# A change to a kernel

A Trainium2 kernel in Tile for eight cores. Each change is traced through the code before it is run; then its result is given, and at the end why.

## The inputs

From the reference program:

~~~python
D_MODEL = 1024
BATCH = 1
SEQ = 1024
DEPTH = 2
N_AB_LAYERS = (DEPTH + 1) // 2
N_C_LAYERS = DEPTH // 2
RG_WIDTH = D_MODEL
RG_BLOCKS = 8
RG_BLOCK_DIM = RG_WIDTH // RG_BLOCKS
RG_CONV = 4
RG_C = 8.0
HG_WIDTH = D_MODEL
HG_HEAD_DIM = 128
HG_HEADS = HG_WIDTH // HG_HEAD_DIM
HG_CHUNK = 64
AB_IN_WIDTH = 2 * RG_WIDTH + 4 * HG_WIDTH
AB_MIX_WIDTH = RG_WIDTH + HG_WIDTH
AB_SPLITS = [RG_WIDTH, 2 * RG_WIDTH, 2 * RG_WIDTH + HG_WIDTH,
             2 * RG_WIDTH + 2 * HG_WIDTH, 2 * RG_WIDTH + 3 * HG_WIDTH]
RW_WIDTH = 2 * D_MODEL
RW_HEAD_DIM = 64
RW_HEADS = RW_WIDTH // RW_HEAD_DIM
RW_LORA = 64
RMS_EPS = 1e-6
GN_EPS = 64e-5
kernel_name = "hybrid_rglru_hgrn2_rwkv7_trunk"
_first_inputs = setup_float32
_narrow_inputs = setup_float32
~~~

The reference program's inputs, by name, type and shape, before any split over the cores:

~~~text
x: bfloat16 [1, 1024, 1024]
ab_norm_g: bfloat16 [1, 1024]
ab_w_in: bfloat16 [1, 1024, 6144]
rg_conv_w: bfloat16 [1, 4, 1024]
rg_conv_b: bfloat16 [1, 1024]
rg_w_a: bfloat16 [1, 8, 128, 128]
rg_b_a: bfloat16 [1, 1024]
rg_w_x: bfloat16 [1, 8, 128, 128]
rg_b_x: bfloat16 [1, 1024]
rg_lambda: bfloat16 [1, 1024]
hg_lb_logits: bfloat16 [2, 1024]
hg_norm_g: bfloat16 [1, 128]
ab_w_out: bfloat16 [1, 2048, 1024]
c_norm_g: bfloat16 [1, 1024]
c_mu: bfloat16 [1, 6, 1024]
c_w_r: bfloat16 [1, 1024, 2048]
c_w_k: bfloat16 [1, 1024, 2048]
c_w_v: bfloat16 [1, 1024, 2048]
c_w_g: bfloat16 [1, 1024, 2048]
c_w0: bfloat16 [1, 2048]
c_w1: bfloat16 [1, 1024, 64]
c_w2: bfloat16 [1, 64, 2048]
c_a0: bfloat16 [1, 2048]
c_a1: bfloat16 [1, 1024, 64]
c_a2: bfloat16 [1, 64, 2048]
c_k_k: bfloat16 [1, 2048]
c_k_a: bfloat16 [1, 2048]
c_r_k: bfloat16 [1, 32, 64]
c_lnx_g: bfloat16 [1, 2048]
c_lnx_b: bfloat16 [1, 2048]
c_w_o: bfloat16 [1, 2048, 1024]
final_g: bfloat16 [1024]
~~~

## The kernel

This version passes the check below. Parts that the changes do not touch are left out, as marked.

~~~python
import math
from contextlib import ExitStack
from concourse import bass, mybir
from concourse import masks as cmasks
from concourse.libnrt import (
    TRN2_NUM_CORES_PER_NODE,
    PhysicalAddress,
    get_dma_mask_from_physical,
    logical_to_physical_core_id,
)
BF = mybir.dt.bfloat16
F32 = mybir.dt.float32
AF = mybir.ActivationFunctionType
OP = mybir.AluOpType
G8 = [list(range(8))]
AX = ("core_a", "core_b", "hbm")
W = 130
NEG = -math.exp(-0.5)
SLOTS = [1, 2, 4, 3, 5, 6, 7]
def input_shard_spec():
    return {
        "rg_conv_w": (None, None, AX),
# ... lines 23 to 43 left out
PA = [
# ... lines 45 to 52 left out
PB = [
# ... lines 54 to 84 left out
def flat_rows(ap, n):
    nd = len(ap.shape)
    f = ap[tuple(slice(None) for _ in range(nd))].flatten()
    return f.rearrange("(r f) -> r f", r=n)
def kernel(tc, ins, outs):
    nc = tc.nc
    V, S, P, T = nc.vector, nc.scalar, nc.gpsimd, nc.tensor
    pid = nc.partition_id()
    E = mybir.EngineType
    CORE3 = {E.Activation, E.DVE, E.PE, E.Pool}
    def mm(out, lhsT, rhs, start=True, stop=True):
        T.matmul(out, lhsT, rhs, start=start, stop=stop, skip_group_check=True)
    def act(out, in_, func, bias=None, scale=1.0, accum_out=None):
        kw = {}
        if bias is not None:
            kw["bias"] = bias
        if accum_out is not None:
            kw["accum_out"] = accum_out
        S.activation(out, in_, func, scale=scale, **kw)
    def ln_exp():
        S.preload_act_table_set("natural_log_exp_and_others")
    def exp_tanh():
        S.preload_act_table_set("exp_and_others")
    def warm(ps, src, n):
        for _ in range(n):
            mm(ps, ident[:], src)
    def flat(x):
        return x.rearrange("p a b -> p (a b)")
    def blk(x):
        return x.rearrange("p (c t) -> p c t", c=8)
    def blk4(x):
        return x.rearrange("p (c t) -> p c t", c=4)
    def a2a(out, in_, pattern, after=None):
        with tc.collective(replica_groups=G8, shared_outs=[out], sems=1) as cc:
            (recv,) = cc.sems
            inc = cc.remote_dma_broadcast_einops(out, in_, remote_sem=recv, **pattern)
            if after is not None:
                after()
            cc.wait_inc(recv, inc, acquire=[out])
    AG = dict(repeat="R p a f -> S p a R f")
    H = [slice(0, 512), slice(512, 1024)]
    HB = [slice(0, 4), slice(4, 8)]
    st_all = ExitStack()
    with st_all:
# ... lines 129 to 135 left out
        ident = cp.tile([128, 128], BF, name="ident")
        prowA = cp.tile([128, 128], BF, name="prowA")
        prowB = cp.tile([128, 128], BF, name="prowB")
        eps = cp.tile([128, 6], F32, name="eps")
        wrk = [wp.tile([128, 8, 256], BF, name=f"wrk{i}") for i in range(3)]
        wrk.append(wg_.tile([128, 8, 256], BF, name="wrk3"))
        lora1 = wp.tile([128, 8, 128], BF, name="lora1")
        lora2 = wp.tile([128, 256], BF, name="lora2")
        wab = wp.tile([128, 2, 128], BF, name="wab")
        wout = wop.tile([128, 16, 1024], BF, name="wout")
        xown = hp.tile([128, 1024], BF, name="xown")
        xh = hp.tile([8, 1024], BF, name="xh")
        esel = hp.tile([8, W], BF, name="esel")
        ish = hp.tile([128, W], BF, name="ish")
        yg = hp.tile([128, 2, 8, W], BF, name="yg")
        DM = hp.tile([128, 32, 128], BF, name="DM")
        DI = {2: 0, 1: 8, 4: 16, 0: 24}
        hT = rp.tile([128, 8, W], BF, name="hT")
        lT = rp.tile([128, 8, 128], BF, name="lT")
        xig = rp.tile([128, 8, 128], BF, name="xig")
        GG = [rp.tile([128, 8], F32, name=f"GG{p}") for p in range(2)]
        hc = rp.tile([128, 16], F32, name="hc")
        m2 = cp.tile([128, 256], BF, name="m2")
        mL = cp.tile([128, 128], BF, name="mL")
        ones = cp.tile([128, 128], BF, name="ones")
        obd = cp.tile([128, 128], BF, name="obd")
        obdh = cp.tile([128, 128], BF, name="obdh")
        cbd = cp.tile([128, 128], BF, name="cbd")
        bdm = cp.tile([128, 2, 128], BF, name="bdm")
        esrc = cp.tile([8, 9], BF, name="esrc")
        PC = {}
# ... lines 167 to 171 left out
        pcols = [cp.tile([128, npar[s_]], F32, name=f"pcol{s_}") for s_ in range(2)]
        def col(name, i=0, n=1):
            s_, o = PC[name]
            return pcols[s_][:, o + i : o + i + n]
        def diag(out, cols, n):
            P.affine_select(
                out=out,
                in_=cols.unsqueeze(2).broadcast_to([128, n, 128]),
                compare_op=OP.is_equal,
                fill=0.0,
                base=0,
                pattern=[[0, n], [-1, 128]],
                channel_multiplier=1,
            )
        lwstk, hpstk = ExitStack(), ExitStack()
        hph = hpstk.enter_context(tc.psum_pool(name="hph", bufs=1))
        with lwstk:
            lw = lwstk.enter_context(tc.sbuf_pool(name="l1w", bufs=1))
            win = [lw.tile([128, 8, 128], BF, name=f"win{j}") for j in range(6)]
            xnT = lw.tile([128, 8, 8, 128], BF, name="xnT")
            def ldw(j):
                nc.sync.dma_start(
                    out=win[j][:],
                    in_=ins["ab_w_in"][0, :, bass.ds(pid * 128 + j * 1024, 128)].rearrange("(k p) f -> p k f", p=128),
                )
# ... lines 197 to 200 left out
            ):
                gbc = xp.tile([128, 1024], BF, name="gbc")
                xn = xp.tile([128, 1024], BF, name="xn")
                xo = xp.tile([128, 8, 128], BF, name="xo")
# ... lines 205 to 229 left out
                ss = xp.tile([128, 1], F32, name="ss")
                rs = xp.tile([128, 1], F32, name="rs")
                junk = xp.tile([128, 1024], BF, name="junk")
# ... lines 233 to 235 left out
                tps = [xps.tile([128, 4, 128], BF, name="xps") for _ in range(2)]
# ... lines 237 to 242 left out
                wps = xps.tile([128, 512], F32, name="wps")
# ... lines 244 to 246 left out
                def later():
                    P.memset(win[1][0:1, 0, 0:1], 0.0)
# ... lines 249 to 273 left out
            hps = [hph.tile([128, 3, W], F32, name=f"hps{i}") for i in range(3)]
            def hview(d):
                return hps[d // 3][:, d % 3, :]
            def hmix(c):
                for d in range(8):
                    for R_ in range(8):
                        mm(hview(d), wout[:, c * 8 + R_, d * 128 : d * 128 + 128], yg[:, c, R_, :], start=False, stop=(R_ == 7 and c == 1))
# ... lines 281 to 284 left out
            ):
                def pt(shape=None, dt=F32):
                    return pp.tile(shape or [128, 512], dt, name="pp")
# ... lines 288 to 290 left out
                dg = lp.tile([128, 4, 128], BF, name="dg")
                diag(dg[:], col("rg_conv_w", 0, 4), 4)
                sc = lp.tile([128, 16], F32, name="sc")
# ... lines 294 to 310 left out
                def proj(j, n):
                    ps = pt()
                    for k in range(8):
                        mm(ps[:], win[j][:, k, :], flat(xnT[:, k])[:, H[n]], start=(k == 0), stop=(k == 7))
                    return ps
# ... lines 316 to 319 left out
                thf = lp.tile([128, 1024], F32, name="thf")
# ... lines 321 to 323 left out
                lf = lp.tile([128, 1024], F32, name="lf")
                ln_exp()
                act(lf[:], thf[:], AF.Ln, scale=sc[:, 8:9], bias=sc[:, 10:11])
                xa = lp.tile([128, 1028], BF, name="xa")
                P.memset(xa[:, 0:4], 0.0)
                ys = lp.tile([128, 2, 8, W], BF, name="ys")
                P.memset(ys[:, :, :, 0:2], 0.0)
                st = lp.tile([128, 8, 128], BF, name="st")
                P.memset(st[:, 0, :], 0.0)
                kf = lp.tile([128, 1024], F32, name="kf")
                cum = lp.tile([128, 1024], F32, name="cum")
# ... lines 335 to 347 left out
                sga = lp.tile([128, 1024], BF, name="sga")
                sgb = lp.tile([128, 1024], BF, name="sgb")
                def silu(dst, n, ps):
                    sg = lp.tile([128, 512], F32, name="sg", tag="sgrr", bufs=2)
                    act(sg[:], ps[:], AF.Tanh, scale=0.5)
                    V.scalar_tensor_tensor(dst[:, H[n]], sg[:], 1.0, ps[:], OP.add, OP.mult)
                xc = lp.tile([128, 1024], BF, name="xc")
# ... lines 355 to 359 left out
                cumn = lp.tile([128, 8, 128], F32, name="cumn")
                cb = blk(cum[:])
                V.tensor_tensor(cumn[:], cb, cb[:, :, 63:64].broadcast_to([128, 8, 128]), OP.subtract)
                gg = lp.tile([128, 8], F32, name="gg")
# ... lines 364 to 366 left out
                thr = lp.tile([128, 1024], F32, name="thr")
                thi = lp.tile([128, 1024], BF, name="thi")
# ... lines 369 to 375 left out
                ep = lp.tile([128, 8, 128], F32, name="ep")
                en = lp.tile([128, 8, 128], F32, name="en")
                tl = lp.tile([128, 1024], F32, name="tl")
                a = lp.tile([128, 1024], F32, name="a", tag="cum")
                asq = lp.tile([128, 1024], F32, name="asq", tag="lf")
                gx = lp.tile([128, 1024], F32, name="gx", tag="thf")
# ... lines 382 to 386 left out
                ki = lp.tile([128, 8, 128], BF, name="ki")
                ke = lp.tile([128, 7, 128], BF, name="ke")
# ... lines 389 to 391 left out
                qd = lp.tile([128, 8, 128], BF, name="qd")
# ... lines 393 to 400 left out
                vn = lp.tile([128, 8, 128], BF, name="vn")
# ... lines 402 to 408 left out
                ken = lp.tile([128, 7, 128], BF, name="ken")
# ... lines 410 to 414 left out
                sT = lp.tile([128, 8, 128], BF, name="sT")
# ... lines 416 to 422 left out
                hsf = lp.tile([128, 1024], F32, name="hsf", tag="lf")
# ... lines 424 to 451 left out
                for c4 in range(2):
                    o2 = lp.tile([128, 512], BF, name="o2", bufs=2)
# ... lines 454 to 456 left out
                    rr = lp.tile([128, 512], F32, name="rr", bufs=2)
# ... lines 458 to 461 left out
                for c4 in range(2):
                    t_ = lp.tile([128, 512], F32, name="t", tag="sgrr", bufs=2)
# ... lines 464 to 472 left out
                V.tensor_copy(ys[:, 1, 1:8, 1:2], ys[:, 1, 0:7, W - 1 : W])
                a2a(yg[:, 1], ys[:, 1], dict(rearrange="R p S f -> S p R f"))
                hmix(0)
        h2stk = ExitStack()
        hq = h2stk.enter_context(tc.sbuf_pool(name="hq", bufs=1, side="right"))
        lo = hq.tile([128, 128], BF, name="lo")
        xi = {i: hq.tile([128, 8, 128], BF, name=f"xi{i}") for i in (3, 0, 2, 1, 4)}
        xi[5] = xig
        vstk, tstk = ExitStack(), ExitStack()
        XV = {}
        with tc.psum_pool(name="ph", bufs=1) as ph, tc.manual_schedule(engines=CORE3):
            V.scalar_tensor_tensor(cbd[:], obd[:], -1.0 / 64, ident[:], OP.mult, OP.add)
            for p in range(2):
                V.tensor_scalar(hc[:, p : p + 1], col("c_w0", p), 0.5, None, OP.mult)
                V.tensor_scalar(hc[:, 2 + p : 3 + p], col("c_a0", p), 0.5, None, OP.mult)
                V.tensor_scalar(hc[:, 4 + p : 5 + p], col("c_k_a", p), 0.5, None, OP.mult)
                V.tensor_scalar(hc[:, 6 + p : 7 + p], col("c_k_a", p), -0.5, 1.0, OP.mult, OP.add)
                V.tensor_scalar(hc[:, 8 + p : 9 + p], col("c_lnx_g", p), 0.5, None, OP.mult)
                V.tensor_scalar(hc[:, 10 + p : 11 + p], col("c_lnx_b", p), 0.5, None, OP.mult)
            sps = ph.tile([128, 256], F32, name="sps")
            h2 = hq.tile([128, 8, W], BF, name="h2")
            hmix(1)
            for i in range(3):
                nd = 3 if i < 2 else 2
                act(h2[:, 3 * i : 3 * i + nd, :], hps[i][:, 0:nd], AF.Square)
            for d in range(8):
                mm(sps[:, 0:W], ones[:], h2[:, d, :], start=(d == 0), stop=(d == 7))
            wps2 = ph.tile([128, 4, 128], F32, name="lerp", bufs=3)
            warm(flat(wps2[:]), wout[:, 0, 0:512], 10)
            rsb = hq.tile([128, W], F32, name="rsb")
            act(rsb[:], sps[:, 0:W], AF.Ln, scale=1.0 / 1024, bias=eps[:, 0:1])
            act(rsb[:], rsb[:], AF.Exp, scale=-0.5)
            exp_tanh()
            u = hq.tile([128, 8, W], BF, name="u")
            dl = hq.tile([128, 8, 128], BF, name="dl")
            for n in range(2):
                for d in range(4 * n, 4 * n + 4):
                    V.scalar_tensor_tensor(u[:, d, :], hview(d), col("c_norm_g", d), rsb[:], OP.mult, OP.mult)
                V.tensor_tensor(dl[:, HB[n]], u[:, HB[n], 1:129], u[:, HB[n], 2:130], OP.subtract)
            def lerp(i, ns=(0, 1)):
                for n in ns:
                    ps = ph.tile([128, 4, 128], F32, name="lerp", bufs=3)
                    for d4 in range(4):
                        d = 4 * n + d4
                        mm(ps[:, d4, :], ident[:], u[:, d, 2:130], start=(d4 == 0), stop=False)
                        mm(ps[:, d4, :], DM[:, DI[i] + d, :], dl[:, d, :], start=False, stop=True)
                    (S.copy if n == 0 else V.tensor_copy)(xi[i][:, HB[n]], ps[:])
            def lerpv(i):
                for d in range(8):
                    V.scalar_tensor_tensor(xi[i][:, d, :], dl[:, d, :], col("c_mu", i * 8 + d), u[:, d, 2:130], OP.mult, OP.add)
            ostk.close()
            vp = vstk.enter_context(tc.sbuf_pool(name="l2v", bufs=1))
            tp = vstk.enter_context(tc.sbuf_pool(name="et", bufs=1))
            vpb = tstk.enter_context(tc.sbuf_pool(name="l2vb", bufs=1))
            tpb = tstk.enter_context(tc.sbuf_pool(name="etb", bufs=1))
            XV[2] = vpb.tile([128, 8, 8, 128], BF, name="xv2")
            XV[0] = vpb.tile([128, 8, 8, 128], BF, name="xv0")
            XV[3] = vp.tile([128, 8, 8, 128], BF, name="xv3")
            with tc.collective(replica_groups=G8, shared_outs=[XV[2][:], lT[:], XV[0][:], XV[3][:]], sems=5) as cc:
                incs = {}
                def send(i, out, in_, pattern):
                    incs[i] = cc.remote_dma_broadcast_einops(out, in_, remote_sem=cc.sems[i], **pattern)
                def recv(i, out):
                    cc.wait_inc(cc.sems[i], incs[i], acquire=[out])
                for n in range(2):
                    lerp(2, (n,))
                    send(n, XV[2][:, HB[n]], xi[2][:, HB[n]], AG)
                lerp(1)
                lerp(4)
                for d in range(8):
                    mm(sps[:, 0:128], lora1[:, d, :], xi[1][:, d, :], start=(d == 0), stop=(d == 7))
                act(lo[0:64, :], sps[0:64, 0:128], AF.Tanh)
                for d in range(8):
                    mm(sps[:, 128:256], lora1[:, d, :], xi[4][:, d, :], start=(d == 0), stop=(d == 7))
                S.copy(lo[64:128, :], sps[64:128, 128:256])
                recv(0, XV[2][:, HB[0]])
                send(2, lT[:], lo[:], dict(repeat="R p f -> S p R f"))
                lerp(0)
                send(3, XV[0][:], xi[0][:], AG)
                for i in range(3):
                    nd = 3 if i < 2 else 2
                    (S.copy if i % 2 == 0 else V.tensor_copy)(hT[:, 3 * i : 3 * i + nd, :], hps[i][:, 0:nd])
                lerpv(3)
                recv(1, XV[2][:, HB[1]])
                send(4, XV[3][:], xi[3][:], AG)
                recv(2, lT[:])
                lerpv(5)
                recv(3, XV[0][:])
                recv(4, XV[3][:])
        hpstk.close()
        h2stk.close()
        hstk.close()
        vgp = st_all.enter_context(tc.sbuf_pool(name="vg", bufs=1, side="right"))
        XV[5] = vgp.tile([128, 8, 8, 128], BF, name="xv5")
        a2a(XV[5][:], xi[5][:], AG)
        el = st_all.enter_context(tc.sbuf_pool(name="el", bufs=1, side="right", reuse_waits="tile"))
        gate = el.tile([128, 2, 1024], BF, name="gate")
        rk = el.tile([128, 2, 1024], BF, name="rk")
        AR = [el.tile([128, 8, 2, 128], BF, name=f"AR{p}") for p in range(2)]
        NB = [el.tile([128, 8, 128], BF, name=f"NB{p}") for p in range(2)]
        KI = [el.tile([128, 8, 128], BF, name=f"KI{p}") for p in range(2)]
        bonv = rk
        VP = el.tile([128, 8, 2, 3, 64], BF, name="VP")
        V.memset(VP[:, :, :, 1, :], 0.0)
        pstk = ExitStack()
        pp = pstk.enter_context(tc.psum_pool(name="pp2", bufs=8))
        pstk.enter_context(tc.manual_schedule(engines=CORE3))
        def proj2(ps, wi, p, xv, n):
            for k in range(8):
                mm(ps[:], wrk[wi][:, k, p * 128 : p * 128 + 128], flat(xv[:, k])[:, H[n]], start=(k == 0), stop=(k == 7))
        def pt2():
            return pp.tile([128, 512], F32, name="pp2")
        kr = [tp.tile([128, 1024], BF, name=f"kr{p}") for p in range(2)]
        ri = [tp.tile([128, 1024], BF, name=f"ri{p}") for p in range(2)]
        kk0 = [tp.tile([128, 1024], BF, name=f"kk0{p}") for p in range(2)]
        tha = [tp.tile([128, 1024], BF, name=f"tha{p}") for p in range(2)]
        Wp = [tp.tile([128, 8, 129], BF, name=f"Wp{p}") for p in range(2)]
        Wn = [tp.tile([128, 8, 128], BF, name=f"Wn{p}") for p in range(2)]
        sss = {}
        order = [(n, p) for n in range(2) for p in range(2)]
        pend = None
        def ssq(item):
            (n_, p_), ksq_ = item
            ps2 = pt2()
            mm(ps2[:], obd[:], ksq_[:])
            sss[(n_, p_)] = ps2
        def kmm(n, p, ks):
            if ks[0] == 0:
                kps[(n, p)] = pt2()
            ps = kps[(n, p)]
            for k in ks:
                mm(ps[:], wrk[0][:, k, p * 128 : p * 128 + 128], flat(XV[2][:, k])[:, H[n]], start=(k == 0), stop=(k == 7))
        def kev(n, p):
            hn = H[n]
            V.tensor_copy(kr[p][:, hn], kps[(n, p)][:])
            V.tensor_scalar(kk0[p][:, hn], kr[p][:, hn], col("c_k_k", p), None, OP.mult)
            ksq = tpb.tile([128, 512], BF, name="ksq", bufs=4)
            V.tensor_tensor(ksq[:], kk0[p][:, hn], kk0[p][:, hn], OP.mult)
            return ((n, p), ksq)
        def rinv(n, p):
            rl = tpb.tile([128, 512], F32, name="rl", bufs=2)
            act(rl[:], sss[(n, p)][:], AF.Ln)
            act(ri[p][:, H[n]], rl[:], AF.Exp, scale=-0.5)
        kps = {}
        lTf = flat(lT[:])
        th = []
        def lora_w():
            for p in range(2):
                t_ = tp.tile([128, 1025], F32, name="th", bufs=2)
                V.memset(t_[:, 0:1], 0.0)
                for n in range(2):
                    ps = pt2()
                    mm(ps[:], lora2[0:64, p * 128 : p * 128 + 128], lTf[0:64, H[n]])
                    act(t_[:, 1 + 512 * n : 513 + 512 * n], ps[:], AF.Tanh, bias=hc[:, p : p + 1], scale=0.5)
                th.append(t_)
        def lora_a():
            for n in range(2):
                for p in range(2):
                    ps = pt2()
                    mm(ps[:], lora2[64:128, p * 128 : p * 128 + 128], lTf[64:128, H[n]])
                    act(tha[p][:, H[n]], ps[:], AF.Tanh, bias=hc[:, 2 + p : 3 + p], scale=0.5)
        def wpart(n, p):
            cum = th[p]
            o_ = 512 * n
            V.tensor_tensor_scan(
                cum[:, o_ + 1 : o_ + 513],
                ones[:, 0:1].broadcast_to([128, 512]),
                cum[:, o_ + 1 : o_ + 513],
                0.0 if n == 0 else cum[:, 512:513],
                OP.add,
                OP.add,
            )
            cb = blk4(cum[:, o_ : o_ + 512])
            mid = cb[:, :, 64:65]
            cn = tp.tile([128, 4, 129], F32, name="cn", bufs=2)
            V.tensor_tensor(cn[:, :, 0:128], cb, mid.broadcast_to([128, 4, 128]), OP.subtract)
            V.tensor_tensor(cn[:, :, 128:129], blk4(cum[:, o_ + 1 : o_ + 513])[:, :, 127:128], mid, OP.subtract)
            ca = blk(cum[:, 0:1024])
            g_ = slice(0, 3) if n == 0 else slice(3, 7)
            g1 = slice(1, 4) if n == 0 else slice(4, 8)
            V.tensor_tensor(GG[p][:, g_].unsqueeze(2), ca[:, g1, 64:65], ca[:, g_, 64:65], OP.subtract)
            act(Wp[p][:, HB[n]], cn[:], AF.Exp, scale=0.5 * NEG)
            act(Wn[p][:, HB[n]], cn[:, :, 1:129], AF.Exp, scale=-0.5 * NEG)
            act(GG[p][:, g_], GG[p][:, g_], AF.Exp, scale=0.5 * NEG)
        def kpart(n, p):
            hn = H[n]
            d_ = {}
            def f1():
                kk = tp.tile([128, 512], BF, name="kk", bufs=2)
                V.scalar_tensor_tensor(kk[:], ri[p][:, hn], 1e12, kk0[p][:, hn], OP.min, OP.mult)
                d_["kk"] = kk
            def f2():
                kk = d_["kk"]
                nb = tp.tile([128, 512], BF, name="nb", bufs=2)
                V.tensor_scalar(nb[:], tha[p][:, hn], -0.5, -0.5, OP.mult, OP.add)
                V.tensor_tensor(nb[:], nb[:], kk[:], OP.mult)
                V.tensor_tensor(NB[p][:, HB[n]], blk4(nb[:]), Wn[p][:, HB[n]], OP.mult)
                V.tensor_tensor(AR[p][:, HB[n], 0, :], blk4(kk[:]), Wp[p][:, HB[n], 0:128], OP.mult)
            def f3():
                kaf = tp.tile([128, 512], BF, name="kaf", bufs=2)
                V.tensor_scalar(kaf[:], tha[p][:, hn], hc[:, 4 + p : 5 + p], hc[:, 6 + p : 7 + p], OP.mult, OP.add)
                V.tensor_tensor(kaf[:], kr[p][:, hn], kaf[:], OP.mult)
                V.tensor_tensor(KI[p][:, HB[n]], blk4(kaf[:]), Wn[p][:, HB[n]], OP.mult)
                d_["kaf"] = kaf
            def f4():
                V.tensor_tensor(rk[:, p, hn], rk[:, p, hn], d_["kaf"][:], OP.mult)
            return [f1, f2, f3, f4]
        def vpart(ps, c):
            for j in range(2):
                for k in range(8):
                    mm(ps[:, j, :], XV[3][:, k, c + j, :], wrk[2][:, k, :], start=(j == 0 and k == 0), stop=(k == 7))
            for j in range(2):
                S.copy(VP[:, c + j, :, 0:3:2, :], ps[:, j, :].rearrange("p (a h v) -> p a h v", a=2, h=2))
        r1 = tp.tile([128, 2, 512], BF, name="r1")
        def rlate(p):
            def f():
                V.tensor_tensor(AR[p][:, 4:8, 1, :], blk4(r1[:, p, :]), Wp[p][:, 4:8, 1:129], OP.mult)
                V.tensor_scalar(rk[:, p, 512:1024], r1[:, p, :], col("c_r_k", p), None, OP.mult)
            return f
        for p in range(2):
            kmm(0, p, range(4))
        lora_w()
        for p in range(2):
            kmm(0, p, range(4, 8))
        lora_a()
        wpart(0, 0)
        ks0 = [kev(0, p) for p in range(2)]
        for k_ in ks0:
            ssq(k_)
        ln_exp()
        for p in range(2):
            rinv(0, p)
        for p in range(2):
            kmm(1, p, range(8))
        wpart(0, 1)
        ks1 = [kev(1, p) for p in range(2)]
        kq = [kpart(0, p) for p in range(2)]
        for f in kq[0][0:3] + kq[1][0:3]:
            f()
        rps = [pt2() for _ in range(2)]
        for p in range(2):
            proj2(rps[p], 1, p, XV[0], 0)
        for k_ in ks1:
            ssq(k_)
        wpart(1, 0)
        for p in range(2):
            V.tensor_tensor(AR[p][:, HB[0], 1, :], blk4(rps[p][:]), Wp[p][:, HB[0], 1:129], OP.mult)
            act(rk[:, p, H[0]], rps[p][:], AF.Copy, scale=col("c_r_k", p))
        for p in range(2):
            kq[p][3]()
            rinv(1, p)
        for p in range(2):
            ps = pt2()
            proj2(ps, 1, p, XV[0], 1)
            S.copy(r1[:, p, :], ps[:])
        for c in (0, 2):
            vpart(pp.tile([128, 2, 256], F32, name="pp2"), c)
        pstk.close()
        tstk.close()
        wo2 = st_all.enter_context(tc.sbuf_pool(name="wo2", bufs=1, side="right"))
        oT = wo2.tile([128, 2, 8, 128], BF, name="oT")
        yT = wo2.tile([128, 2, 1024], BF, name="yT")
        NPQ = 3
        PQ = [[wo2.tile([128, 2, 2, 128], BF, name=f"PQ{i}{h}") for h in range(2)] for i in range(NPQ)]
# ... lines 737 to 739 left out
        St = wo2.tile([128, 2, 2, 128], BF, name="St")
        P.memset(St[:, 0], 0.0)
        late = {}
        def load_late():
# ... lines 744 to 746 left out
            wo = wo3.tile([128, 16, 1024], BF, name="wo")
# ... lines 748 to 752 left out
            fgb = wo3.tile([128, 1024], BF, name="fgb")
            nc.sync.dma_start(out=fgb[:], in_=ins["final_g"][:].unsqueeze(0).broadcast_to([128, 1024]))
            og = wo3.tile([128, 2, 8, 128], BF, name="og")
            fin = wo3.tile([128, 8, 1024], BF, name="fin_")
            late.update(wo=wo, fgb=fgb, og=og, fin=fin)
        with (
            tc.sbuf_pool(name="ck", bufs=3, side="right") as ck,
            tc.psum_pool(name="pr", bufs=3) as prp,
            tc.psum_pool(name="ps", bufs=5) as psp,
            tc.manual_schedule(engines=CORE3),
        ):
            B = [dict() for _ in range(8)]
            m2b = m2[:].unsqueeze(1).broadcast_to([128, 2, 256])
            mLb = mL[:].unsqueeze(1).broadcast_to([128, 2, 128])
            load = [0.0, 0.0]
            def pick(n):
                ca, cd = 50 + n * 0.84, 65 + n * 1.04
                if load[0] + ca <= load[1] + cd:
                    load[0] += ca
                    return 0
                load[1] += cd
                return 1
            def ev(out, in_, n):
                (S.copy if pick(n) == 0 else V.tensor_copy)(out, in_)
            def dve(n):
                load[1] += 65 + n * 1.04
            def hs(h):
                return slice(h * 64, h * 64 + 64)
            def vwin(c, p, h):
                return VP[:, c, p, h : h + 2, :].rearrange("p a b -> p (a b)")
            def pre(c):
                b = B[c]
                def s12(h, which):
                    def f():
                        key = "M1" if which == 0 else "M2"
                        if key not in b:
                            b[key] = ck.tile([128, 2, 2, 256], BF, name=key, bufs=5)
                        src = NB if which == 0 else KI
                        s = psp.tile([128, 2, 256], F32, name="ps")
                        for p in range(2):
                            mm(s[:, p, :], src[p][hs(h), c, :], AR[p][hs(h), c].rearrange("p a b -> p (a b)"), start=(p == 0))
                        dst = b[key][:, :, h]
                        if pick(512) == 0:
                            S.copy(dst, s[:])
                            P.affine_select(
                                out=dst.rearrange("p a (q t) -> p a q t", q=2),
                                in_=dst.rearrange("p a (q t) -> p a q t", q=2),
                                compare_op=OP.is_ge,
                                fill=0.0,
                                base=-1,
                                pattern=[[0, 2], [1, 2], [1, 128]],
                                channel_multiplier=-1,
                            )
                        else:
                            V.tensor_tensor(dst, s[:], m2b, OP.mult)
                    return f
                def s3(h):
                    def f():
                        if "X" not in b:
                            b["X"] = ck.tile([128, 2, 2, 128], BF, name="X", bufs=3)
                        s = psp.tile([128, 2, 128], F32, name="ps")
                        for p in range(2):
                            mm(s[:, p, :], AR[p][hs(h), c, 0, :], NB[p][hs(h), c, :], start=(p == 0))
                        V.tensor_tensor(b["X"][:, :, h], s[:], mLb, OP.mult)
                        dve(256)
                    return f
                def dgf():
                    b["dg"] = ck.tile([128, 2, 128], BF, name="dg", bufs=5)
                    for p in range(2):
                        diag(b["dg"][:, p : p + 1, :], GG[p][:, c : c + 1], 1)
                def bkf():
                    b["BK"] = ck.tile([128, 2, 2, 128], BF, name="BK", bufs=5)
                    s = psp.tile([128, 2, 2, 128], F32, name="ps")
                    for p in range(2):
                        mm(s[:, p, 0, :], NB[p][:, c, :], b["dg"][:, p, :], start=(p == 0))
                        mm(s[:, p, 1, :], KI[p][:, c, :], b["dg"][:, p, :], start=False)
                    ev(b["BK"][:], s[:], 512)
                return [s12(0, 0), s3(0), s12(1, 0), s3(1), s12(0, 1), s12(1, 1)], ([bkf] if c < 7 else []), dgf
            def r0(c):
                b = B[c]
                R = prp.tile([128, 2, 2, 128], F32, name="R")
# ... lines 834 to 840 left out
                Rs = ck.tile([128, 2, 2, 128], BF, name="Rs", bufs=5)
                ev(Rs[:], R[:], 512)
                b["Rs"] = Rs
            def level_a(c, lev):
# ... lines 845 to 847 left out
                if lev < 6:
                    nT = psp.tile([128, 2, 2, 128], F32, name="ps")
# ... lines 850 to 852 left out
                    XTn = ck.tile([128, 2, 2, 128], BF, name="XT", bufs=6)
                    ev(XTn[:], nT[:], 512)
                    if lev < 5:
                        nX = psp.tile([128, 2, 2, 128], F32, name="ps")
# ... lines 857 to 859 left out
                        Xn = ck.tile([128, 2, 2, 128], BF, name="Xn", bufs=5)
# ... lines 861 to 864 left out
            def level_b(c, lev):
# ... lines 866 to 870 left out
                if lev < 6:
                    Rn = ck.tile([128, 2, 2, 128], BF, name="Rs", bufs=5)
# ... lines 873 to 879 left out
            def post(c):
                b = B[c]
                def zf():
                    pq_ = b["PQ"]
                    z = psp.tile([128, 2, 128], F32, name="ps")
                    for p in range(2):
                        for h in range(2):
                            mm(z[:, p, :], pq_[h][:, p, 0, :], b["M1"][:, p, h, 128:256], start=(h == 0), stop=(h == 1))
                    b["Z"] = ck.tile([128, 2, 128], BF, name="Z")
                    for p in range(2):
                        V.tensor_tensor(b["Z"][:, p], z[:, p], AR[p][:, c, 1, :], OP.add)
                        dve(128)
                def mf():
                    pq_ = b["PQ"]
                    mt = psp.tile([128, 2, 128], F32, name="ps")
                    for p in range(2):
                        for h in range(2):
                            mm(mt[:, p, h * 64 : h * 64 + 64], pq_[h][:, p, 0, :], b["BK"][:, p, 0, h * 64 : h * 64 + 64], start=(p == 0 and h == 0), stop=True)
                    b["MT"] = ck.tile([128, 2, 128], BF, name="MT")
                    V.tensor_tensor(b["MT"][:], mt[:], b["dg"][:], OP.add)
                    dve(256)
                def sf():
                    pq_ = b["PQ"]
                    s_ = St[:, c % 2]
                    if c < 7:
                        sn = psp.tile([128, 2, 128], F32, name="ps")
                        for p in range(2):
                            for h in range(2):
                                mm(sn[:, p, hs(h)], b["BK"][:, p, 1, :], VP[:, c, p, 2 * h, :], start=(h == 0), stop=False)
                                mm(sn[:, p, hs(h)], b["BK"][:, p, 0, :], pq_[h][:, p, 1, hs(h)], start=False, stop=False)
                            mm(sn[:, p, :], b["MT"][:, p, :], s_[:, p, :], start=False, stop=True)
                        V.tensor_tensor(St[:, (c + 1) % 2], sn[:], bdm[:], OP.mult)
                        dve(256)
                def yf():
                    pq_ = b["PQ"]
                    s_ = St[:, c % 2]
                    y = psp.tile([128, 2, 128], F32, name="ps")
                    for p in range(2):
                        for h in range(2):
                            mm(y[:, p, :], vwin(c, p, h), b["M2"][:, p, h, 128:256], start=(h == 0), stop=False)
                            mm(y[:, p, :], pq_[h][:, p, 1, :], b["M1"][:, p, h, 128:256], start=False, stop=False)
                        mm(y[:, p, :], s_[:, p, :], b["Z"][:, p, :], start=False, stop=True)
                    ev(yT[:, :, c * 128 : c * 128 + 128], y[:], 256)
                return ([mf, zf, sf, yf]) if c < 7 else [zf, yf]
            def gpart(p, n):
                d_ = {}
                def f(j):
                    def g_():
                        if j == 0:
                            d_["ps"] = psp.tile([128, 512], F32, name="ps")
                        ps = d_["ps"]
                        for k in range(2 * j, 2 * j + 2):
                            mm(ps[:], wrk[3][:, k, p * 128 : p * 128 + 128], flat(XV[5][:, k])[:, H[n]], start=(k == 0), stop=(k == 7))
                        if j == 3:
                            sg = ck.tile([128, 512], F32, name="sg", bufs=1)
                            act(sg[:], ps[:], AF.Tanh, scale=0.5)
                            load[0] += 478
                            V.scalar_tensor_tensor(gate[:, p, H[n]], sg[:], 1.0, ps[:], OP.add, OP.mult)
                            dve(512)
                    return g_
                return [f(j) for j in range(4)]
            def bonus(p, n):
                d_ = {}
                def fa():
                    vt_ps = psp.tile([128, 4, 128], F32, name="ps")
                    for c4 in range(4):
                        c = 4 * n + c4
                        mm(vt_ps[:, c4, :], vwin(c, p, 0), ident[:], start=(c4 == 0), stop=False)
                        mm(vt_ps[:, c4, :], vwin(c, p, 1), ident[:], start=False, stop=True)
                    d_["vt"] = ck.tile([128, 512], BF, name="vt", bufs=2)
                    ev(d_["vt"][:], flat(vt_ps[:]), 512)
                def fb():
                    ps2 = psp.tile([128, 512], F32, name="ps")
                    mm(ps2[:], obdh[:], rk[:, p, H[n]])
                    V.tensor_tensor(bonv[:, p, H[n]], ps2[:], d_["vt"][:], OP.mult)
                    dve(512)
                return [fa, fb]
            def gn(c0, nc_):
                w_ = nc_ * 128
                sl = slice(c0 * 128, c0 * 128 + w_)
                d_ = {}
                def fa():
                    yc = psp.tile([128, 2, w_], F32, name="ps")
                    for p in range(2):
                        mm(yc[:, p, :], cbd[:], yT[:, p, sl], start=(p == 0))
                    y2 = ck.tile([128, 2, w_], BF, name="y2", bufs=1)
                    act(y2[:], yc[:], AF.Square)
                    load[0] += 478
                    d_.update(yc=yc, y2=y2)
                def fb():
                    vs = psp.tile([128, 2 * w_], F32, name="ps")
                    mm(vs[:], obd[:], flat(d_["y2"][:]))
                    rl = ck.tile([128, 2, w_], F32, name="rlg", bufs=1)
                    act(flat(rl[:]), vs[:], AF.Ln, scale=1.0 / 64, bias=eps[:, 1:2])
                    act(rl[:], rl[:], AF.Exp, scale=-0.5)
                    load[0] += 1000
                    yn = ck.tile([128, 2, w_], BF, name="yn", bufs=1)
                    V.tensor_tensor(yn[:], d_["yc"][:], rl[:], OP.mult)
                    dve(512)
                    d_["yn"] = yn
                def fc():
                    yn = d_["yn"]
                    for p in range(2):
                        V.tensor_scalar(yn[:, p], yn[:, p], hc[:, 8 + p : 9 + p], hc[:, 10 + p : 11 + p], OP.mult, OP.add)
                    V.tensor_tensor(yn[:], yn[:], bonv[:, :, sl], OP.add)
                    V.tensor_tensor(oT[:, :, c0 : c0 + nc_, :], yn[:].rearrange("p a (b c) -> p a b c", b=nc_), gate[:, :, sl].rearrange("p a (b c) -> p a b c", b=nc_), OP.mult)
                    load[1] += 1200
                return [fa, fb, fc]
            start = [(7 * c) // 3 for c in range(8)]
            queue = []
            def put(fs_, step):
                queue.extend((step * 6, f) for f in fs_)
            pres = [pre(c) for c in range(8)]
            for f in pres[0][0] + pres[1][0]:
                f()
            def vlate(c):
                d_ = {}
                def f(j):
                    def g_():
                        if j == 0:
                            d_["ps"] = psp.tile([128, 2, 256], F32, name="ps")
                        ps = d_["ps"]
                        for k in range(4 * (j % 2), 4 * (j % 2) + 4):
                            mm(ps[:, j // 2, :], XV[3][:, k, c + j // 2, :], wrk[2][:, k, :], start=(j == 0 and k == 0), stop=(k == 7))
                        if j == 3:
                            for i in range(2):
                                S.copy(VP[:, c + i, :, 0:3:2, :], ps[:, i, :].rearrange("p (a h v) -> p a h v", a=2, h=2))
                                load[0] += 264
                    return g_
                return [f(j) for j in range(4)]
            def dl_(f, ns_a, ns_d):
                def g_():
                    load[0] += ns_a
                    load[1] += ns_d
                    f()
                return g_
            kp = [[dl_(f, 0, 900) for f in kpart(1, p)] for p in range(2)]
            for c in range(3):
                pres[c][2]()
            put(pres[2][0], start[2] - 1)
            put(pres[0][1] + pres[1][1] + pres[3][0], start[3] - 1)
            put([dl_(lambda: wpart(1, 1), 1100, 2000), dl_(rlate(0), 0, 600)] + kp[0] + vlate(4), start[4] - 2)
            put([dl_(rlate(1), 0, 600)] + kp[1] + [pres[3][2], pres[4][2]], start[4] - 2)
            put(pres[4][0] + pres[2][1], start[4] - 1)
            put(vlate(6) + [pres[5][2]] + pres[5][0] + pres[3][1], start[5] - 1)
            put([load_late, exp_tanh] + gpart(0, 0) + gpart(1, 0) + gpart(0, 1) + gpart(1, 1) + [ln_exp], start[6] - 1)
            put(pres[4][1] + [pres[6][2]] + pres[6][0], start[6] - 1)
            ba, bb = bonus(0, 0), bonus(1, 0)
            put([ba[0], bb[0], pres[5][1][0], ba[1], bb[1], lambda: enable(0)], start[7] - 1)
            put(pres[7][0], start[7] - 1)
            bc, bd = bonus(0, 1), bonus(1, 1)
            put([bc[0], bd[0], pres[6][1][0], bc[1], bd[1], lambda: enable(1)], start[7] + 2)
            nstep = start[7] + 7
            done = [0]
# ... lines 1034 to 1037 left out
            def try_gn():
                while groups:
                    c0, n_ = groups[0]
                    if (c0 + n_ - 1) in posted and (c0 // 4) in enabled:
                        groups.pop(0)
                        fa, fb, fc = gn(c0, n_)
                        q1.extend([(1, fa), (3, fb), (3, fc)])
                    else:
                        return
            def enable(n):
                enabled.add(n)
                try_gn()
            def pop(pos):
                if q1 and pos - last1[0] >= q1[0][0]:
                    last1[0] = pos
                    q1.pop(0)[1]()
                cnt, best = 0, 0
                for dl_, _ in queue:
                    cnt += 1
                    left = max(1, dl_ - pos)
                    best = max(best, -(-cnt // left))
                for _ in range(best):
                    if queue:
                        queue.pop(0)[1]()
            for step in range(nstep):
# ... lines 1063 to 1067 left out
                for i, c in enumerate(act_c):
# ... lines 1069 to 1072 left out
                    if step == start[c] + 6:
                        fs_ = post(c)
                        q1.extend(zip((1, 1, 2, 1) if c < 7 else (1, 2), fs_))
                        posted.add(c)
                        try_gn()
            for _, f in queue:
# ... lines 1079 to 1091 left out
        ):
            fo = [po.tile([128, 512], F32, name=f"fo{n}") for n in range(2)]
            fs = fp.tile([128, 2], F32, name="fs")
            mine = fp.tile([128, 1024], BF, name="mine")
# ... lines 1096 to 1098 left out
            wps = po.tile([128, 512], F32, name="wps")
            warm(wps[:], wo[:, 0, 0:512], 10)
            for n in range(2):
# ... lines 1102 to 1104 left out
                jk = fp.tile([128, 512], BF, name="jk", bufs=2)
                act(jk[:], fo[n][:], AF.Square, accum_out=fs[:, n : n + 1])
            f1 = fp.tile([128, 1], F32, name="f1")
            V.tensor_tensor(f1[:], fs[:, 0:1], fs[:, 1:2], OP.add)
            f2 = fp.tile([128, 1], F32, name="f2")
# ... lines 1110 to 1120 left out
~~~

## The check

Each version is built for the chip and then run in the instruction-level simulator with its race detector on. The run must end, and the outputs must be finite and agree with the reference within bounds. A version can fail by a data race, a semaphore race, a deadlock, NaN or inf, wrong values, a read of memory that it has not written, or a refusal by the build. The simulator fills memory that was never written with NaN and refuses most reads of bytes that still belong to an earlier tile. Tile gives a tile its slot at its first write; tiles of one tag take their slots in the order in which the code first writes them, while other ready work may be reordered; a deadlock over slots is found when the kernel is built.

## Change 1, to the kernel above

~~~diff
--- before.py
+++ after.py
@@ -526,7 +526,7 @@
             vpb = tstk.enter_context(tc.sbuf_pool(name="l2vb", bufs=1))
             tpb = tstk.enter_context(tc.sbuf_pool(name="etb", bufs=1))
             XV[2] = vpb.tile([128, 8, 8, 128], BF, name="xv2")
-            XV[0] = vpb.tile([128, 8, 8, 128], BF, name="xv0")
+            XV[0] = vp.tile([128, 8, 8, 128], BF, name="xv0")
             XV[3] = vp.tile([128, 8, 8, 128], BF, name="xv3")
             with tc.collective(replica_groups=G8, shared_outs=[XV[2][:], lT[:], XV[0][:], XV[3][:]], sems=5) as cc:
                 incs = {}
@@ -564,7 +564,6 @@
         hstk.close()
         vgp = st_all.enter_context(tc.sbuf_pool(name="vg", bufs=1, side="right"))
         XV[5] = vgp.tile([128, 8, 8, 128], BF, name="xv5")
-        a2a(XV[5][:], xi[5][:], AG)
         el = st_all.enter_context(tc.sbuf_pool(name="el", bufs=1, side="right", reuse_waits="tile"))
         gate = el.tile([128, 2, 1024], BF, name="gate")
         rk = el.tile([128, 2, 1024], BF, name="rk")
@@ -573,7 +572,7 @@
         KI = [el.tile([128, 8, 128], BF, name=f"KI{p}") for p in range(2)]
         bonv = rk
         VP = el.tile([128, 8, 2, 3, 64], BF, name="VP")
-        V.memset(VP[:, :, :, 1, :], 0.0)
+        a2a(XV[5][:], xi[5][:], AG, after=lambda: P.memset(VP[:, :, :, 1, :], 0.0))
         pstk = ExitStack()
         pp = pstk.enter_context(tc.psum_pool(name="pp2", bufs=8))
         pstk.enter_context(tc.manual_schedule(engines=CORE3))
@@ -582,12 +581,14 @@
                 mm(ps[:], wrk[wi][:, k, p * 128 : p * 128 + 128], flat(xv[:, k])[:, H[n]], start=(k == 0), stop=(k == 7))
         def pt2():
             return pp.tile([128, 512], F32, name="pp2")
-        kr = [tp.tile([128, 1024], BF, name=f"kr{p}") for p in range(2)]
-        ri = [tp.tile([128, 1024], BF, name=f"ri{p}") for p in range(2)]
-        kk0 = [tp.tile([128, 1024], BF, name=f"kk0{p}") for p in range(2)]
-        tha = [tp.tile([128, 1024], BF, name=f"tha{p}") for p in range(2)]
-        Wp = [tp.tile([128, 8, 129], BF, name=f"Wp{p}") for p in range(2)]
-        Wn = [tp.tile([128, 8, 128], BF, name=f"Wn{p}") for p in range(2)]
+        def both(name, shape):
+            return {(n, p): (tpb if n == 0 else tp).tile(shape, BF, name=f"{name}{n}{p}") for n in range(2) for p in range(2)}
+        kr = both("kr", [128, 512])
+        ri = both("ri", [128, 512])
+        kk0 = both("kk0", [128, 512])
+        tha = both("tha", [128, 512])
+        Wp = both("Wp", [128, 4, 129])
+        Wn = both("Wn", [128, 4, 128])
         sss = {}
         order = [(n, p) for n in range(2) for p in range(2)]
         pend = None
@@ -604,15 +605,15 @@
                 mm(ps[:], wrk[0][:, k, p * 128 : p * 128 + 128], flat(XV[2][:, k])[:, H[n]], start=(k == 0), stop=(k == 7))
         def kev(n, p):
             hn = H[n]
-            V.tensor_copy(kr[p][:, hn], kps[(n, p)][:])
-            V.tensor_scalar(kk0[p][:, hn], kr[p][:, hn], col("c_k_k", p), None, OP.mult)
+            (S.copy if n == 0 else V.tensor_copy)(kr[n, p][:], kps[(n, p)][:])
+            V.tensor_scalar(kk0[n, p][:], kr[n, p][:], col("c_k_k", p), None, OP.mult)
             ksq = tpb.tile([128, 512], BF, name="ksq", bufs=4)
-            V.tensor_tensor(ksq[:], kk0[p][:, hn], kk0[p][:, hn], OP.mult)
+            V.tensor_tensor(ksq[:], kk0[n, p][:], kk0[n, p][:], OP.mult)
             return ((n, p), ksq)
         def rinv(n, p):
             rl = tpb.tile([128, 512], F32, name="rl", bufs=2)
             act(rl[:], sss[(n, p)][:], AF.Ln)
-            act(ri[p][:, H[n]], rl[:], AF.Exp, scale=-0.5)
+            act(ri[n, p][:], rl[:], AF.Exp, scale=-0.5)
         kps = {}
         lTf = flat(lT[:])
         th = []
@@ -630,7 +631,7 @@
                 for p in range(2):
                     ps = pt2()
                     mm(ps[:], lora2[64:128, p * 128 : p * 128 + 128], lTf[64:128, H[n]])
-                    act(tha[p][:, H[n]], ps[:], AF.Tanh, bias=hc[:, 2 + p : 3 + p], scale=0.5)
+                    act(tha[n, p][:], ps[:], AF.Tanh, bias=hc[:, 2 + p : 3 + p], scale=0.5)
         def wpart(n, p):
             cum = th[p]
             o_ = 512 * n
@@ -651,28 +652,28 @@
             g_ = slice(0, 3) if n == 0 else slice(3, 7)
             g1 = slice(1, 4) if n == 0 else slice(4, 8)
             V.tensor_tensor(GG[p][:, g_].unsqueeze(2), ca[:, g1, 64:65], ca[:, g_, 64:65], OP.subtract)
-            act(Wp[p][:, HB[n]], cn[:], AF.Exp, scale=0.5 * NEG)
-            act(Wn[p][:, HB[n]], cn[:, :, 1:129], AF.Exp, scale=-0.5 * NEG)
+            act(Wp[n, p][:], cn[:], AF.Exp, scale=0.5 * NEG)
+            act(Wn[n, p][:], cn[:, :, 1:129], AF.Exp, scale=-0.5 * NEG)
             act(GG[p][:, g_], GG[p][:, g_], AF.Exp, scale=0.5 * NEG)
         def kpart(n, p):
             hn = H[n]
             d_ = {}
             def f1():
-                kk = tp.tile([128, 512], BF, name="kk", bufs=2)
-                V.scalar_tensor_tensor(kk[:], ri[p][:, hn], 1e12, kk0[p][:, hn], OP.min, OP.mult)
+                kk = tp.tile([128, 512], BF, name="kk", bufs=1)
+                V.scalar_tensor_tensor(kk[:], ri[n, p][:], 1e12, kk0[n, p][:], OP.min, OP.mult)
                 d_["kk"] = kk
             def f2():
                 kk = d_["kk"]
-                nb = tp.tile([128, 512], BF, name="nb", bufs=2)
-                V.tensor_scalar(nb[:], tha[p][:, hn], -0.5, -0.5, OP.mult, OP.add)
+                nb = tp.tile([128, 512], BF, name="nb", bufs=1)
+                V.tensor_scalar(nb[:], tha[n, p][:], -0.5, -0.5, OP.mult, OP.add)
                 V.tensor_tensor(nb[:], nb[:], kk[:], OP.mult)
-                V.tensor_tensor(NB[p][:, HB[n]], blk4(nb[:]), Wn[p][:, HB[n]], OP.mult)
-                V.tensor_tensor(AR[p][:, HB[n], 0, :], blk4(kk[:]), Wp[p][:, HB[n], 0:128], OP.mult)
+                V.tensor_tensor(NB[p][:, HB[n]], blk4(nb[:]), Wn[n, p][:], OP.mult)
+                V.tensor_tensor(AR[p][:, HB[n], 0, :], blk4(kk[:]), Wp[n, p][:, :, 0:128], OP.mult)
             def f3():
-                kaf = tp.tile([128, 512], BF, name="kaf", bufs=2)
-                V.tensor_scalar(kaf[:], tha[p][:, hn], hc[:, 4 + p : 5 + p], hc[:, 6 + p : 7 + p], OP.mult, OP.add)
-                V.tensor_tensor(kaf[:], kr[p][:, hn], kaf[:], OP.mult)
-                V.tensor_tensor(KI[p][:, HB[n]], blk4(kaf[:]), Wn[p][:, HB[n]], OP.mult)
+                kaf = tp.tile([128, 512], BF, name="kaf", bufs=1)
+                V.tensor_scalar(kaf[:], tha[n, p][:], hc[:, 4 + p : 5 + p], hc[:, 6 + p : 7 + p], OP.mult, OP.add)
+                V.tensor_tensor(kaf[:], kr[n, p][:], kaf[:], OP.mult)
+                V.tensor_tensor(KI[p][:, HB[n]], blk4(kaf[:]), Wn[n, p][:], OP.mult)
                 d_["kaf"] = kaf
             def f4():
                 V.tensor_tensor(rk[:, p, hn], rk[:, p, hn], d_["kaf"][:], OP.mult)
@@ -683,27 +684,21 @@
                     mm(ps[:, j, :], XV[3][:, k, c + j, :], wrk[2][:, k, :], start=(j == 0 and k == 0), stop=(k == 7))
             for j in range(2):
                 S.copy(VP[:, c + j, :, 0:3:2, :], ps[:, j, :].rearrange("p (a h v) -> p a h v", a=2, h=2))
-        r1 = tp.tile([128, 2, 512], BF, name="r1")
-        def rlate(p):
-            def f():
-                V.tensor_tensor(AR[p][:, 4:8, 1, :], blk4(r1[:, p, :]), Wp[p][:, 4:8, 1:129], OP.mult)
-                V.tensor_scalar(rk[:, p, 512:1024], r1[:, p, :], col("c_r_k", p), None, OP.mult)
-            return f
         for p in range(2):
             kmm(0, p, range(4))
         lora_w()
         for p in range(2):
             kmm(0, p, range(4, 8))
-        lora_a()
         wpart(0, 0)
         ks0 = [kev(0, p) for p in range(2)]
+        lora_a()
+        for p in range(2):
+            kmm(1, p, range(8))
         for k_ in ks0:
             ssq(k_)
         ln_exp()
         for p in range(2):
             rinv(0, p)
-        for p in range(2):
-            kmm(1, p, range(8))
         wpart(0, 1)
         ks1 = [kev(1, p) for p in range(2)]
         kq = [kpart(0, p) for p in range(2)]
@@ -714,19 +709,13 @@
             proj2(rps[p], 1, p, XV[0], 0)
         for k_ in ks1:
             ssq(k_)
-        wpart(1, 0)
         for p in range(2):
-            V.tensor_tensor(AR[p][:, HB[0], 1, :], blk4(rps[p][:]), Wp[p][:, HB[0], 1:129], OP.mult)
             act(rk[:, p, H[0]], rps[p][:], AF.Copy, scale=col("c_r_k", p))
+            V.tensor_tensor(AR[p][:, HB[0], 1, :], blk4(rps[p][:]), Wp[0, p][:, :, 1:129], OP.mult)
         for p in range(2):
             kq[p][3]()
             rinv(1, p)
-        for p in range(2):
-            ps = pt2()
-            proj2(ps, 1, p, XV[0], 1)
-            S.copy(r1[:, p, :], ps[:])
-        for c in (0, 2):
-            vpart(pp.tile([128, 2, 256], F32, name="pp2"), c)
+        vpart(pp.tile([128, 2, 256], F32, name="pp2"), 0)
         pstk.close()
         tstk.close()
         wo2 = st_all.enter_context(tc.sbuf_pool(name="wo2", bufs=1, side="right"))
@@ -1016,10 +1005,27 @@
             kp = [[dl_(f, 0, 900) for f in kpart(1, p)] for p in range(2)]
             for c in range(3):
                 pres[c][2]()
-            put(pres[2][0], start[2] - 1)
+            put(vlate(2) + pres[2][0], start[2] - 1)
             put(pres[0][1] + pres[1][1] + pres[3][0], start[3] - 1)
-            put([dl_(lambda: wpart(1, 1), 1100, 2000), dl_(rlate(0), 0, 600)] + kp[0] + vlate(4), start[4] - 2)
-            put([dl_(rlate(1), 0, 600)] + kp[1] + [pres[3][2], pres[4][2]], start[4] - 2)
+            def rlate(p):
+                d_ = {}
+                def f(j):
+                    def g_():
+                        if j == 0:
+                            d_["ps"] = psp.tile([128, 512], F32, name="ps")
+                        ps = d_["ps"]
+                        for k in range(2 * j, 2 * j + 2):
+                            mm(ps[:], wrk[1][:, k, p * 128 : p * 128 + 128], flat(XV[0][:, k])[:, H[1]], start=(k == 0), stop=(k == 7))
+                        if j == 3:
+                            act(rk[:, p, H[1]], ps[:], AF.Copy, scale=col("c_r_k", p))
+                            V.tensor_tensor(AR[p][:, HB[1], 1, :], blk4(ps[:]), Wp[1, p][:, :, 1:129], OP.mult)
+                            load[0] += 571
+                            dve(512)
+                    return g_
+                return [f(j) for j in range(4)]
+            put([dl_(lambda: wpart(1, 0), 1100, 2000), dl_(lambda: wpart(1, 1), 1100, 2000)], start[3] - 1)
+            put(rlate(0) + kp[0] + vlate(4), start[4] - 2)
+            put(rlate(1) + kp[1] + [pres[3][2], pres[4][2]], start[4] - 2)
             put(pres[4][0] + pres[2][1], start[4] - 1)
             put(vlate(6) + [pres[5][2]] + pres[5][0] + pres[3][1], start[5] - 1)
             put([load_late, exp_tanh] + gpart(0, 0) + gpart(1, 0) + gpart(0, 1) + gpart(1, 1) + [ln_exp], start[6] - 1)
~~~

### Trace

1. Inventory, in the diff's order.
 - `XV[0]` moves from pool `vpb` (closed by `tstk`) to `vp` (entered on `vstk`).
 - `a2a(XV[5]...)` moves below the `el` tiles. The `VP` zero memset moves from Vector to GpSimd, as its `after` callback.
 - `kr, ri, kk0, tha, Wp, Wn` become dicts keyed (n, p). The n=0 halves sit in `tpb`, the n=1 halves in `tp`.
 - `kev` copies with ScalarE for n=0. `rinv`, `lora_a`, `wpart` and `kpart` are re-indexed.
 - Tags `kk`, `nb`, `kaf` go from `bufs=2` to `bufs=1`.
 - `r1` and the old `rlate` are removed.
 - The early order changes: `lora_a` goes after `ks0`, `kmm(1, p)` before `ssq`, and `wpart(1, 0)`, the second `proj2` and `vpart(..., 2)` leave this phase.
 - The queue gains `vlate(2)`, a new four-part `rlate(p)`, `wpart(1, 0)` and an earlier `wpart(1, 1)`.

2. `XV[0]`. Is it alive at its last read? The new `rlate` reads `flat(XV[0][:, k])` from the queue, after `tstk.close()`. `vp` also holds `XV[3]`, which `vlate(6)` reads later in the same FIFO queue than `rlate(1)`. Whatever lifetime serves `XV[3]` also serves `XV[0]`. `load_late` is partly left out, but it is queued behind both.

3. Space per partition. `vp` grows by 16384 bytes and `vpb` shrinks by the same amount. Six n=0 pairs move from `tp` to `tpb`: five at 2 x 1024 and `Wp` at 2 x 1032, so 12304 bytes. `tp` also loses three slots of 1024 and `r1` of 2048, so 5120. The peak with all four pools open is 5120 bytes lower. After `tstk.close()`, `vp` plus `tp` changes by 16384 - 12304 - 5120 = -1040. No space failure arises from this.

4. `VP` memset. Can GpSimd write it? `VP` is in SBUF, and memset is an ordinary operation there; the Trainium skill's GPSIMD page denies that engine only PSUM. The stripe `VP[:, :, :, 1, :]` is disjoint from the `0:3:2` stripes that `vpart` writes, and readers through `vwin` are tile accesses that Tile tracks. The payload `xi[5]` is `xig`, from `rp`, which this diff does not touch.

5. Re-indexed names. Is every (n, p) entry written before it is read?
 - `kr[0,p]` and `kk0[0,p]`: written by `kev(0,p)`, read in `kpart(0,p)`.
 - `tha[0,p]` and `tha[1,p]`: written by `lora_a`, which still precedes `kq`.
 - `ri[0,p]`: written by `rinv(0,p)`. `ri[1,p]`: written before the phase ends.
 - `Wp[0,p]` and `Wn[0,p]`: written by `wpart(0,p)`, and both calls precede the `kq` run.
 - `Wp[1,p]` and `Wn[1,p]`: written by the queued `wpart` pair, ahead of `rlate(0)`.
 No n=0 tile is read after `tstk.close()`, since `kpart(0, p)` is finished by then. Shapes match: `[128,4,129]` sliced `0:128` against `blk4` of 512.

6. PSUM slots in `pp2`, eight in all. First writes run: `kps` n=0 (2), `lora_w` (4), `lora_a` (4), `kps` n=1 (2), `ssq` (2), `rps` (2), `ssq` (2), `vpart` (1). Tiles 9 and 10 need two released slots; `lora_w` tiles and `kps` n=0 have ScalarE readers issued before them. Tiles 17 and 18 follow `lora_a` releases, and tile 19 follows the `kev(1,p)` reads. No wait points forward here.

7. The single-slot tags, run in the code's order. The line is `for f in kq[0][0:3] + kq[1][0:3]: f()`, so the Vector order is f1(0), f2(0), f3(0), f1(1), f2(1), f3(1).
 - `kk`: f1(0) writes it and f2(0) reads it last; f1(1) comes after. One slot suffices.
 - `nb`: written and read only within f2. One slot suffices.
 - `kaf`: f3(0) writes it, uses it for `KI[0]`, and stores `d_["kaf"] = kaf`. Who reads it last? f4: `V.tensor_tensor(rk[:, p, hn], rk[:, p, hn], d_["kaf"][:], OP.mult)`. So kaf(0) is not released at the end of f3(0).

8. When is f4(0) issued? It is `kq[p][3]()`, in the loop after `proj2`, `ssq(ks1)` and the `rk` activation. That is after f3(1) on Vector. f3(1) makes the second `kaf` tile, and its first write is `V.tensor_scalar(kaf[:], tha[n, p][:], ...)`. With `bufs=1` that write needs the slot of kaf(0), whose last reader is f4(0).

9. Could f4(0) overtake f3(1)? Its other input, `rk[:, 0, H[0]]`, comes from ScalarE and does not depend on f3(1), so free reordering might rescue it. But the phase is opened with `pstk.enter_context(tc.manual_schedule(engines=CORE3))`, and `CORE3` contains `E.DVE`. Vector keeps the written order, and the Trainium skill's PSUM page states that VectorE's queue is strict FIFO. So f3(1) waits for f4(0), which stands behind it on the same queue. The old `bufs=2` gave both tiles a slot, and that margin is what the change removes.

10. Could the two calls have separate slots? Both use `tp.tile(..., name="kaf", bufs=1)` in one pool with no other tag, so they share one. The queued pair is harmless: `kp[0]` runs f1 to f4 before `kp[1]` starts.

11. Remaining queue places, briefly.
 - `vlate(2)` is due at 3 x 6 = 18 and chunk 2 starts at step 4, so `VP` chunks 2 and 3 are written first.
 - `wpart(1, p)` precedes `pres[3][2]`, the first reader of `GG` column 3.
 - `rlate(p)` writes `rk` H[1] before f4 of `kp[p]` reads it, and `AR` chunks 4 to 7 before `pres[4][0]`.
 - In `rlate` ScalarE and Vector both read one PSUM bank; Tile serializes the pair. Vector has one PSUM input.

12. Weighing. Space, lifetimes and indices hold up. The `kaf` cycle is independent of timing and of data: f3(1) needs a slot that only a later Vector instruction frees. It is met while the kernel is being built, before any simulated value exists. The forecast is a deadlock over the `kaf` slot. The remaining doubt is whether the manual schedule would let f4(0) move ahead of f3(1).

Verdict before the run: it deadlocks (chance of passing: 5 in 100).

### Result

The version deadlocked.

~~~text
concourse.bass_interp.DeadlockException: Deadlock detected!
Tile kaf_1222 (needed by I-1223, InstTensorScalarPtr from kernel.py::674) is waiting for a slot of tag 'kaf' (without tag= or offset=, a tile's tag is its name) of pool 'et' (bufs=1); all of that tag's slots are held by kaf_1211.
If the tiles on a line above must be live at the same time, raise bufs= for their tag or give some of them another tag.
Core 0, ins I-1224, InstTensorTensor from kernel.py::675 deadlocked waiting for instruction I-1223, InstTensorScalarPtr from kernel.py::674 to complete in instruction I-1224
Core 0, ins I-1225, InstTensorTensor from kernel.py::676 deadlocked waiting for instruction I-1224, InstTensorTensor from kernel.py::675 to complete in instruction I-1225
Core 0, ins I-1249, InstTensorTensor from kernel.py::714 deadlocked waiting for instruction I-1225, InstTensorTensor from kernel.py::676 to start in instruction I-1249
Core 0, ins I-1251, InstTensorTensor from kernel.py::714 deadlocked waiting for instruction I-1249, InstTensorTensor from kernel.py::714 to start in instruction I-1251
Core 0, ins I-1252, InstTensorTensor from kernel.py::679 deadlocked waiting for instruction I-1251, InstTensorTensor from kernel.py::714 to start in instruction I-1252
Core 0, ins I-1256, InstTensorTensor from kernel.py::679 deadlocked waiting for instruction I-1224, InstTensorTensor from kernel.py::675 to complete in instruction I-1256
Core 0, ins I-1256, InstTensorTensor from kernel.py::679 deadlocked waiting for instruction I-1252, InstTensorTensor from kernel.py::679 to start in instruction I-1256
Core 0, ins I-1280, BassTilePoolBoundary (release boundary of pool pp2) from kernel.py::719 deadlocked waiting for instruction I-1251, InstTensorTensor from kernel.py::714 to complete in instruction I-1280
[cut]
~~~

## Trying a fix

Steps 7 to 9 of the trace already found this fault. In the message, kaf_1222 is the second `kaf` tile, first written by I-1223 (line 674, f3 of p=1), and kaf_1211 is that of p=0, held for the f4 at line 679, I-1252. Restoring two slots for `kaf` alone is enough.

~~~diff
--- before.py
+++ after.py
@@ -671,5 +671,5 @@
                 V.tensor_tensor(AR[p][:, HB[n], 0, :], blk4(kk[:]), Wp[n, p][:, :, 0:128], OP.mult)
             def f3():
-                kaf = tp.tile([128, 512], BF, name="kaf", bufs=1)
+                kaf = tp.tile([128, 512], BF, name="kaf", bufs=2)
                 V.tensor_scalar(kaf[:], tha[n, p][:], hc[:, 4 + p : 5 + p], hc[:, 6 + p : 7 + p], OP.mult, OP.add)
                 V.tensor_tensor(kaf[:], kr[n, p][:], kaf[:], OP.mult)
~~~

With two slots, both f3 calls write before either f4 reads, and the queued pair needs only one. The slot costs 1024 bytes in `tp`: the early peak stays 4096 below the passing kernel, and after `tstk.close()` the total is 16 bytes lower, or equal if tiles are padded to 32 bytes. `kk` and `nb` end within f2, so one slot serves each. The remaining risk is a fault hidden in the moved queue work, whose PSUM tiles stay open across several items. Chance of passing: 88 in 100.

The patched version passed the check.

The run confirms that two `kaf` slots end the wait for the check; it was not run on a chip. The patch cures the fault, adds no order and gives up 1024 bytes per partition of the saving. "stays 4096 below" holds unpadded: with tiles padded to 32 bytes, the four split `Wp` tiles cost 64 more, leaving 4032. Taking the n=0 `kaf` tiles from `tpb`, with two slots there, would also do.

## Why change 1 failed

The deciding rule: a slot is free only after its tile's last reader, and where both are on one engine in fixed order, that reader has to stand before the first write of the tile that reuses the slot. It comes from the code, through `d_["kaf"]` and `tc.manual_schedule(engines=CORE3)`; the message names the tag and its holder. Before the change, `bufs=2` protected these lines.

On a chip. The build stops while the instructions are being ordered, so no program exists and nothing reaches a chip.

The trace in hindsight. Steps 7 to 9 decided it, and they hold. The sums in step 3 recount as written for unpadded tiles: 12304 moved, 5120 dropped, -1040 left after `tstk` closes.

The result settles the doubt left in step 12: `f4` for p=0 did not move ahead of `f3` for p=1. The pass of the patched version settles for the check the places closed in steps 2 to 6 and 11, and the single slots of `kk` and `nb` that step 7 closed. Step 2 leaned lightly on `load_late`, which is partly left out; the pass shows no fault there.

To carry over. When a tag's `bufs` is cut, above all in a manually ordered phase, find each tile's last reader, including one reached through a stored reference. Check that it neither stands behind the first write of the tile that must reuse its slot (with one slot, the next tile of that tag) in one engine's fixed order, nor waits for that write through other instructions.
